# Stick-breaking attention: hi/lo float32r split of the softplus for the triangular matmul, in-place softplus buffer, and K rows staged in the V row buffer

A Trainium2 kernel in raw Bass, reviewed for correctness before it was run.

## The reference

~~~python
import jax, jax.numpy as jnp
from jax import lax
import numpy as np
D_MODEL = 1024
BATCH = 1
SEQ = 1024
DEPTH = 2
DEC_BATCH = 8
DEC_SEQ = 4
PAST_LEN = 256
PAGE_SIZE = 128
N_A_LAYERS = DEPTH // 2
N_B_LAYERS = DEPTH - N_A_LAYERS
SGU_CHUNK = 128
SGU_GROUPS = 8
SGU_GROUP_DIM = D_MODEL // SGU_GROUPS
N_HEADS = 16
HEAD_DIM = D_MODEL // N_HEADS
SB_BLOCK = 128
SB_BIAS_INIT = -8.0
D_FF = ((8 * D_MODEL // 3 + 255) // 256) * 256
NORM_EPS = 1e-6
kernel_name = 'yoco_sgu_stickbreaking_decode_step'
def rmsnorm(x, g):
    xf = x.astype(jnp.float32)
    r = lax.rsqrt(jnp.mean(xf * xf, axis=-1, keepdims=True) + NORM_EPS)
    return (xf * r).astype(x.dtype) * g
def swiglu(x, wg, wu, wd):
    return (jax.nn.silu(x @ wg) * (x @ wu)) @ wd
def sgu_mixer(xn, w_in, v_g, ws, bs, w_out, chunk_len):
    B, T, _ = xn.shape
    z = jax.nn.gelu(xn @ w_in, approximate=False)
    u, v = jnp.split(z, 2, axis=-1)
    v = rmsnorm(v, v_g)
    vc = v.reshape(B, T // chunk_len, chunk_len, SGU_GROUPS, SGU_GROUP_DIM)
    mask = jnp.tril(jnp.ones((chunk_len, chunk_len), dtype=bool))
    w = jnp.where(mask, ws[:, :chunk_len, :chunk_len], 0.0)
    s = jnp.einsum('gts,bnsgd->bntgd', w, vc) + bs[:, :chunk_len].T[None, None, :, :, None]
    y = (u * s.reshape(B, T, D_MODEL)) @ w_out
    return y, v
def stick_breaking(q, k, v, bias, q_pos, k_pos):
    z = jnp.einsum('bthd,bshd->bhts', q, k).astype(jnp.float32) * (HEAD_DIM ** -0.5) \
        + bias.astype(jnp.float32)[None, :, None, None]
    causal = k_pos[None, :] < q_pos[:, None]
    log_beta = jax.nn.log_sigmoid(z)
    log_rest = jnp.where(causal, jax.nn.log_sigmoid(-z), 0.0)
    after = lax.cumsum(log_rest, axis=3, reverse=True) - log_rest
    a = jnp.where(causal, jnp.exp(log_beta + after), 0.0)
    out = jnp.einsum('bhts,bshd->bthd', a, v.astype(jnp.float32))
    return out.astype(q.dtype)
def stick_breaking_prompt(q, k, v, bias):
    B, T, H, Dh = q.shape
    nb = T // SB_BLOCK
    qb = q.reshape(B, nb, SB_BLOCK, H, Dh).transpose(1, 0, 2, 3, 4)
    qpos = jnp.arange(T, dtype=jnp.int32).reshape(nb, SB_BLOCK)
    kpos = jnp.arange(T, dtype=jnp.int32)
    out = lax.map(lambda a: stick_breaking(a[0], k, v, bias, a[1], kpos), (qb, qpos))
    return out.transpose(1, 0, 2, 3, 4).reshape(B, T, H, Dh)
def shared_kv(h, kv_norm_g, w_k, w_v):
    B, T, _ = h.shape
    hn = rmsnorm(h, kv_norm_g)
    k = (hn @ w_k).reshape(B, T, N_HEADS, HEAD_DIM)
    v = (hn @ w_v).reshape(B, T, N_HEADS, HEAD_DIM)
    return k, v
def setup_inputs(seed: int = 0) -> dict:
    key = jax.random.key(seed)
    ks = jax.random.split(key, 24)
    n_pages = PAST_LEN // PAGE_SIZE
    n_used = DEC_BATCH * n_pages
    n_phys = (n_used * 5) // 4
    def w(k, shape, fan_in):
        return jax.random.normal(k, shape, jnp.float32) * (fan_in ** -0.5)
    def gain(k, shape):
        return 1.0 + 0.02 * jax.random.normal(k, shape, jnp.float32)
    perm = jax.random.permutation(ks[4], n_phys)[:n_used]
    page_table = perm.reshape(DEC_BATCH, n_pages).astype(jnp.int32)
    return {
        'x_prompt': jax.random.normal(ks[0], (BATCH, SEQ, D_MODEL), jnp.float32),
        'x_sample': jax.random.normal(ks[1], (DEC_BATCH, DEC_SEQ, D_MODEL), jnp.float32),
        'cache_k': jax.random.normal(ks[2], (n_phys, PAGE_SIZE, N_HEADS, HEAD_DIM), jnp.float32),
        'cache_v': jax.random.normal(ks[3], (n_phys, PAGE_SIZE, N_HEADS, HEAD_DIM), jnp.float32),
        'page_table': page_table,
        'norm_mix_g': gain(ks[5], (DEPTH, D_MODEL)),
        'a_w_in': w(ks[6], (N_A_LAYERS, D_MODEL, 2 * D_MODEL), D_MODEL),
        'a_v_g': gain(ks[7], (N_A_LAYERS, D_MODEL)),
        'a_ws': w(ks[8], (N_A_LAYERS, SGU_GROUPS, SGU_CHUNK, SGU_CHUNK), SGU_CHUNK),
        'a_bs': 1.0 + 0.02 * jax.random.normal(ks[9], (N_A_LAYERS, SGU_GROUPS, SGU_CHUNK), jnp.float32),
        'a_w_out': w(ks[10], (N_A_LAYERS, D_MODEL, D_MODEL), D_MODEL),
        'kv_norm_g': gain(ks[11], (D_MODEL,)),
        'w_k': w(ks[12], (D_MODEL, D_MODEL), D_MODEL),
        'w_v': w(ks[13], (D_MODEL, D_MODEL), D_MODEL),
        'b_w_q': w(ks[14], (N_B_LAYERS, D_MODEL, D_MODEL), D_MODEL),
        'b_sb_bias': SB_BIAS_INIT + 0.1 * jax.random.normal(ks[21], (N_B_LAYERS, N_HEADS), jnp.float32),
        'b_w_o': w(ks[15], (N_B_LAYERS, D_MODEL, D_MODEL), D_MODEL),
        'norm_ffn_g': gain(ks[16], (DEPTH, D_MODEL)),
        'w_gate': w(ks[17], (DEPTH, D_MODEL, D_FF), D_MODEL),
        'w_up': w(ks[18], (DEPTH, D_MODEL, D_FF), D_MODEL),
        'w_down': w(ks[19], (DEPTH, D_FF, D_MODEL), D_FF),
        'norm_final_g': gain(ks[20], (D_MODEL,)),
    }
def reference(x_prompt, x_sample, cache_k, cache_v, page_table, norm_mix_g, a_w_in, a_v_g, a_ws, a_bs,
              a_w_out, kv_norm_g, w_k, w_v, b_w_q, b_sb_bias, b_w_o, norm_ffn_g, w_gate, w_up, w_down,
              norm_final_g):
    B, T, _ = x_prompt.shape
    DB, L, _ = x_sample.shape
    past = page_table.shape[1] * cache_k.shape[1]
    h_p, h_s = x_prompt, x_sample
    sgu_states = []
    for layer in range(DEPTH):
        if layer < N_A_LAYERS:
            i = layer
            yp, _ = sgu_mixer(rmsnorm(h_p, norm_mix_g[layer]), a_w_in[i], a_v_g[i], a_ws[i], a_bs[i],
                              a_w_out[i], SGU_CHUNK)
            ys, v_rows = sgu_mixer(rmsnorm(h_s, norm_mix_g[layer]), a_w_in[i], a_v_g[i], a_ws[i], a_bs[i],
                                   a_w_out[i], L)
            sgu_states.append(v_rows)
        else:
            if layer == N_A_LAYERS:
                k_p, v_p = shared_kv(h_p, kv_norm_g, w_k, w_v)
                k_s, v_s = shared_kv(h_s, kv_norm_g, w_k, w_v)
                k_past = cache_k[page_table].reshape(DB, past, N_HEADS, HEAD_DIM)
                v_past = cache_v[page_table].reshape(DB, past, N_HEADS, HEAD_DIM)
                k_all = jnp.concatenate([k_past, k_s], axis=1)
                v_all = jnp.concatenate([v_past, v_s], axis=1)
                kpos_s = jnp.arange(past + L, dtype=jnp.int32)
                qpos_s = past + jnp.arange(L, dtype=jnp.int32)
            j = layer - N_A_LAYERS
            q_p = (rmsnorm(h_p, norm_mix_g[layer]) @ b_w_q[j]).reshape(B, T, N_HEADS, HEAD_DIM)
            yp = stick_breaking_prompt(q_p, k_p, v_p, b_sb_bias[j]).reshape(B, T, D_MODEL) @ b_w_o[j]
            q_s = (rmsnorm(h_s, norm_mix_g[layer]) @ b_w_q[j]).reshape(DB, L, N_HEADS, HEAD_DIM)
            ys = stick_breaking(q_s, k_all, v_all, b_sb_bias[j], qpos_s, kpos_s).reshape(DB, L, D_MODEL) @ b_w_o[j]
        h_p = h_p + yp
        h_s = h_s + ys
        h_p = h_p + swiglu(rmsnorm(h_p, norm_ffn_g[layer]), w_gate[layer], w_up[layer], w_down[layer])
        h_s = h_s + swiglu(rmsnorm(h_s, norm_ffn_g[layer]), w_gate[layer], w_up[layer], w_down[layer])
    y_prompt = rmsnorm(h_p, norm_final_g)
    y_sample = rmsnorm(h_s, norm_final_g)
    sgu_v_sample = jnp.stack(sgu_states, axis=0)
    return (y_prompt, y_sample, k_p, v_p, k_s, v_s, sgu_v_sample)
_drawn_inputs = setup_inputs
def setup_inputs(seed=0):
    import zlib
    import numpy as np
    out = dict(_drawn_inputs(seed))
    spreads = {}
    factors = {'cache_k': 6.479,
     'cache_v': 5.131,
     'a_v_g': 8.328,
     'a_bs': 4.701,
     'kv_norm_g': 7.724,
     'b_w_q': 4.004,
     'b_sb_bias': 8.0,
     'norm_ffn_g': 3.193,
     'norm_final_g': 8.565}
    for name, (base, spread) in spreads.items():
        noise = np.random.default_rng([zlib.crc32(name.encode()), seed]).standard_normal(out[name].shape)
        drawn = base * np.exp(spread * noise) if base else spread * noise
        out[name] = __import__('jax').numpy.asarray(drawn.astype(out[name].dtype))
    for name, factor in factors.items():
        out[name] = (out[name] * factor).astype(out[name].dtype)
    return out
~~~

## The kernel before

This version passed the check below.

Parts that the change does not touch are left out, as marked.

~~~python
from contextlib import ExitStack
import concourse.bass as bass
from concourse import mybir
P = 128
F32 = mybir.dt.float32
F32R = mybir.dt.float32r
I32 = mybir.dt.int32
ALU = mybir.AluOpType
ACT = mybir.ActivationFunctionType
D = 1024
KT = D // P
SEQ = 1024
DB, DL = 8, 4
RS = DB * DL
R = SEQ + RS
RT = SEQ // P
NC = 3
CH = R // NC
HEADS, HD = 16, 64
PAIRS = HEADS // 2
DFF = 2816
FT = DFF // P
FG = FT // 2
PAST, PAGE = 256, 128
PAGES = PAST // PAGE
EPS = 1e-6
TB = 512
SP_CAP = 40.0
MASKED = -float(2 ** 100)
Q_SGU, Q_WOUT = 0, 16
Q_FFN = [24, 24 + 6 * FG + 24 + 8]
Q_KQV = Q_FFN[0] + 6 * FG
Q_O = Q_KQV + 3 * PAIRS
Q_END = Q_FFN[1] + 6 * FG
T_SGU = 0
T_WOUT = T_SGU + 3 * KT
T_FFN = [T_WOUT + KT, 0]
T_KQV = T_FFN[0] + 4 * FG + 8 * FG
T_O = T_KQV + 3
T_FFN[1] = T_O + KT
T_END = T_FFN[1] + 12 * FG
X_LOAD = 0
X_NORM = [3 + 2 * RT + 1]
X_NORM.append(X_NORM[0] + NC)
X_VT = X_NORM[1] + NC
X_NORM.append(X_VT + 3 * KT)
X_NORM.append(X_NORM[2] + NC)
X_KV = X_NORM[3] + NC
X_ATT = X_KV + 6
X_NORM.append(X_ATT + 10 * PAIRS - 6)
X_Y = X_NORM[4] + NC
X_FINAL = X_Y + 3 * KT
# ... lines 53 to 75 left out
FREED = freed_by()
# ... lines 77 to 79 left out
UNITS = attention_units()
NU = len(UNITS)
LATER = [u for u, (b, j, e, c0) in enumerate(UNITS) if j > 0]
NL = len(LATER)
PROJ_AT = [0, 1, 2, 3, 4, 5, 16, 17, 18]
PAGE_AT = [6, 7, 8, 9]
K_ROWS_AT = [10, 11, 12]
V_ROWS_AT = [20, 21, 22]
S_START = 7
S_SCORES = [8, 9, 10, 11]
S_CAP, S_LOG, S_SOFT, S_LATER, S_VALUES = 11, 12, 13, 14, 15
OUT1_AT, OUT0_AT = 18, 2
PG = 4
Y_DVE = 5
SC = DB * 2 * DL
def lagging(p, c, s, lag):
    if s >= lag:
        return (p, c, s - lag) if s - lag < NU else None
    return (p - 1, 1 - c, s - lag + NU) if not isinstance(p, int) or p > 0 else None
def yoco_step(nc, x_prompt, x_sample, cache_k, cache_v, page_table, norm_mix_g, a_w_in, a_v_g, a_ws, a_bs, a_w_out,
              kv_norm_g, w_k, w_v, b_w_q, b_sb_bias, b_w_o, norm_ffn_g, w_gate, w_up, w_down, norm_final_g,
# ... lines 101 to 103 left out
    with ExitStack() as ctx:
        def sb(name, shape, dt=F32, where=ctx):
            return where.enter_context(nc.sbuf_tensor(name, shape, dt))
        def sem(name):
            return ctx.enter_context(nc.semaphore(name))
        h = sb("h", [P, KT, R])
        r_row = sb("r_row", [P, R])
        scratch = sb("scratch", [P, R])
        w_raw = sb("w_raw", [P, 2, D])
        w_hi = sb("w_hi", [P, 2, D], F32R)
        w_lo = sb("w_lo", [P, 2, D], F32R)
        ident = sb("ident", [P, P])
        ident_r = sb("ident_r", [P, P], F32R)
        neg_ones = sb("neg_ones", [P, P])
        neg_tri = sb("neg_tri", [P, P])
        mask_r = sb("mask_r", [P, P], F32R)
        gains = sb("gains", [P, 7 * KT])
        ones_col = sb("ones_col", [P, KT])
        eps = sb("eps", [P, 1])
        head_bias = sb("head_bias", [P, HEADS])
        pair_bias = sb("pair_bias", [P, 2, 2])
        r_col = sb("r_col", [P, RT + 1])
        inputs = ExitStack()
        in_hi = sb("in_hi", [P, KT, R], F32R, inputs)
        in_lo = sb("in_lo", [P, KT, R], F32R, inputs)
        with ExitStack() as sgu:
            ws_t = sb("ws_t", [P, KT, P], where=sgu)
            ws_s = sb("ws_s", [RS, KT, RS], where=sgu)
# ... lines 132 to 142 left out
            r_v = sb("r_v", [P, R], where=sgu)
        with ExitStack() as ffn:
            w_hi2 = sb("w_hi2", [P, 2, D], F32R, ffn)
            w_lo2 = sb("w_lo2", [P, 2, D], F32R, ffn)
            hid_hi = sb("hid_hi", [P, 2, 2, R], F32R, ffn)
            hid_lo = sb("hid_lo", [P, 2, 2, R], F32R, ffn)
            gate = sb("gate", [P, 2, R], where=ffn)
            up = sb("up", [P, 2, R], where=ffn)
        o_all = h
        with ExitStack() as att:
            k_t = sb("k_t", [P, 2, R], where=att)
            q_t = sb("q_t", [P, 2, R], where=att)
            k_row = sb("k_row", [P, RT + 1, P], where=att)
            vv_row = sb("vv_row", [P, 2, RT + 1, P], where=att)
            z_fn = sb("z_fn", [P, 2, TB], where=att)
            sp = sb("sp", [P, 3, TB], where=att)
            sp_sum = sb("sp_sum", [P, 2, 2, TB], where=att)
            a_t = sb("a_t", [P, 2, TB], where=att)
            k_page = sb("k_page", [P, DB * PAGES, P], where=att)
            k_page_t = sb("k_page_t", [P, 2, PG, P], where=att)
            v_page = sb("v_page", [P, DB * PAGES, P], where=att)
            q_blk = sb("q_blk", [P, DB, 2 * DL], where=att)
            s_fn = sb("s_fn", [P, 3, SC], where=att)
            s_sp = s_a = s_fn
            s_bias = sb("s_bias", [1, DB, 2, DL], where=att)
            s_mask = sb("s_mask", [RS, DB, 2, DL], where=att)
            page_ids = sb("page_ids", [1, DB * PAGES], I32, att)
        with ExitStack() as out_proj:
            h_kept = sb("h_kept", [P, KT, R], where=out_proj)
# ... lines 172 to 177 left out
        ps = ctx.enter_context(nc.psum_tensor("ps", [P, 6, TB], F32))
        aux = ctx.enter_context(nc.psum_tensor("aux", [P, 2, TB], F32))
# ... lines 180 to 203 left out
        y_ready = sem("y_ready")
        sgu_out = [sem("sgu_out0"), sem("sgu_out1")]
        silu_done = sem("silu_done")
        prod_done = sem("prod_done")
        hid_hi_done = sem("hid_hi_done")
        hid_ready = sem("hid_ready")
        bias_done = sem("bias_done")
        z_done = sem("z_done")
        m_done = sem("m_done")
        e_done = sem("e_done")
        l_done = sem("l_done")
        sp_done = sem("sp_done")
        sum_done = sem("sum_done")
        c_done = sem("c_done")
        a_done = sem("a_done")
        pv_done = sem("pv_done")
        o_out = sem("o_out")
        k_out = sem("k_out")
        v_out = sem("v_out")
        ids_in = sem("ids_in")
        chunk_done = sem("chunk_done")
        chunk_out = sem("chunk_out")
        s_mask_done = sem("s_mask_done")
        q_blk_zero = sem("q_blk_zero")
        q_blk_done = sem("q_blk_done")
# ... lines 229 to 236 left out
        s_ad = sem("s_ad")
        s_pv = sem("s_pv")
        s_out = sem("s_out")
        kept = sem("kept")
# ... lines 241 to 245 left out
        def tile_ps(t):
            return ps[:, 3 * (t % 2):3 * (t % 2) + 3, :]
        def chunks(ap):
            return ap.rearrange("p (c j) -> p c j", c=NC)
        def slot(q):
            for q0 in Q_FFN:
                if q0 <= q < q0 + 6 * FG and (q - q0) % 4 >= 2:
                    return w_hi2[:, (q - q0) % 2], w_lo2[:, (q - q0) % 2]
            return w_hi[:, q % 2], w_lo[:, q % 2]
        def as32(ap):
            return ap.bitcast(F32)
        w_in0, w_out0 = a_w_in[0], a_w_out[0]
# ... lines 258 to 360 left out
        def _(pool):
            gp = nc.gpsimd
            gp.memset(ident[:], 0.0)
            gp.memset(neg_ones[:], -1.0)
            gp.memset(neg_tri[:], -1.0)
            gp.memset(scratch[:, 0:P], 0.0)
            gp.memset(eps[:], EPS)
            gp.memset(ones_col[:], 1.0)
            gp.memset(ws_s[:], 0.0).then_inc(pool_const, 1)
            pool.wait_ge(pool_const, 1)
            gp.affine_select(out=ident[:], in_=ident[:], pattern=[[-1, P]], compare_op=ALU.not_equal, fill=1.0,
                             base=0, channel_multiplier=1)
            gp.affine_select(out=neg_tri[:], in_=neg_tri[:], pattern=[[-1, P]], compare_op=ALU.is_ge, fill=0.0,
                             base=0, channel_multiplier=1)
            gp.affine_select(out=scratch[:, 0:P], in_=scratch[:, 0:P], pattern=[[1, P]], compare_op=ALU.is_gt,
                             fill=MASKED, base=0, channel_multiplier=-1).then_inc(pool_const, 1)
            pool.wait_ge(pool_const, 2)
            gp.tensor_copy(ident_r[:], ident[:])
            gp.tensor_copy(mask_r[:], scratch[:, 0:P]).then_inc(pool_const, 1)
            for n in range(2):
                pool.wait_ge(aux_out, X_LOAD + 2 + n)
                part = ws_t[:, 4 * n:4 * n + 4, :]
                gp.affine_select(out=part, in_=part, pattern=[[0, 4], [1, P]], compare_op=ALU.is_ge, fill=0.0,
                                 base=0, channel_multiplier=-1).then_inc(ws_masked, 1)
            def split(q, step, i, par, gain, scaled, ring=2, used=tile_done):
                at = q + step * i
                half = at // 2 if isinstance(at, int) else q // 2 + (step // 2) * i
                pool.wait_ge(raw_in[par], 16 * (half + 1))
                if q >= 2:
                    f = FREED[q - ring]
                    pool.wait_ge(used, f if isinstance(i, int) and i == 0
                                 else f + (FREED[q - ring + step] - f) * i)
                raw = w_raw[:, par, :].rearrange("p (k m) -> p k m", k=KT)
                hi, lo = (x.rearrange("p (k m) -> p k m", k=KT) for x in slot(q))
                if gain is None:
                    one = ones_col[:].unsqueeze(2).to_broadcast([P, KT, P])
                    gp.tensor_tensor(hi, raw, one, ALU.mult).then_inc(w_hi_done, 1)
                else:
                    g8 = gains[:, KT * gain:KT * gain + KT].unsqueeze(2).to_broadcast([P, KT, P])
                    gp.tensor_tensor(hi, raw, g8, ALU.mult).then_inc(w_hi_done, 1)
                    gp.tensor_tensor(raw, raw, g8, ALU.mult).then_inc(w_scaled, 1)
                    pool.wait_ge(w_scaled, scaled)
                pool.wait_ge(w_hi_done, at + 1)
                gp.tensor_tensor(lo, raw, as32(hi), ALU.subtract).then_inc(w_ready, 1)
            scaled = 0
            pool.wait_ge(aux_out, X_LOAD + 1)
# ... lines 407 to 448 left out
            pool.wait_ge(sq_added, 4 * KT)
            gp.memset(s_mask[:], 0.0).then_inc(s_mask_done, 1)
            pool.wait_ge(s_mask_done, 1)
            gp.affine_select(out=s_mask[:], in_=s_mask[:], pattern=[[DL, DB], [0, 2], [1, DL]], compare_op=ALU.is_gt,
# ... lines 453 to 465 left out
            pool.wait_ge(o_out, 2 * PAIRS)
            pool.wait_ge(k_out, 32 * PAIRS)
            pool.wait_ge(v_out, 32 * PAIRS)
            for n in range(KT):
                gp.tensor_tensor(h_kept[:, n, :], as32(in_hi[:, n, :]), as32(in_lo[:, n, :]), ALU.add)\
# ... lines 471 to 476 left out
        def _(pe):
# ... lines 478 to 498 left out
            def row_sums(event):
                pe.wait_ge(sq_added, KT * (event + 1))
                for c in range(NC):
                    x = X_NORM[event] + c
                    aux_free(x)
                    mm(aux[:, x % 2, 0:CH], neg_ones[:], scratch[:, c * CH:c * CH + CH],
                       start=True, stop=True).then_inc(aux_done, 1)
            def to_rows(src, x, par):
                for rnd in range(3):
# ... lines 508 to 553 left out
            def spatial(g, par, t, tpar):
# ... lines 555 to 561 left out
                mm(out[:, SEQ:R], v_row[0:RS, par, RT, :], w32.rearrange("p o t -> p (o t)"),
                   start=True, stop=True).then_inc(tile_done, 1)
            pe.wait_ge(ws_masked, 2)
            pe.wait_ge(ws_s_in, 16 * DB)
# ... lines 566 to 584 left out
            def ffn(layer, first_input, event):
                t0, q0 = T_FFN[layer], Q_FFN[layer]
                def down(t, g, g_at, buf, q, slab, with_result=False):
                    pe.wait_ge(hid_ready, FT * layer + 2 * g_at + 2)
                    pe.wait_ge(w_ready, q + 2)
                    for n in range(KT):
# ... lines 591 to 593 left out
                        for f in range(2):
                            hi, lo = slot(slab + f)
                            for m, (w, x) in enumerate(((hi, hid_hi), (hi, hid_lo), (lo, hid_hi))):
                                for c in range(NC):
                                    last = mm(out[:, c, 0:CH], w[:, ns], x[:, buf, f, c * CH:c * CH + CH],
                                              start=(f == 0 and m == 0), stop=(f == 1 and m == 2))
                        last.then_inc(tile_done, 1)
                        if with_result and n >= 2:
                            result_to_rows(n - 2)
                project(t0, 0, q0, q0, first_input)
# ... lines 604 to 615 left out
            pj = aux[:, 0, 0:CH]
            zs = ps[:, 5, 0:3 * SC]
            os_ = ps[:, 5, 3 * SC:4 * SC]
            def scores(p, c, u):
                b, j, e, c0 = UNITS[u]
                z = ps[:, u % 4, c0:TB]
                rows = slice(HD * e, HD * e + HD)
                if u >= 4 or not isinstance(p, int) or p > 0:
                    pe.wait_ge(a_done, NU * p + u - 3)
                diag = P * j >= TB * b
                last = mm(z, k_t[rows, c, P * j:P * j + P], q_t[rows, c, TB * b + c0:TB * b + TB],
                          start=True, stop=not diag, skip_group_check=True)
                if diag:
                    last = mm(z[:, 0:P], ident_r[:], mask_r[:], start=False, stop=True, skip_group_check=True)
                last.then_inc(z_done, 1)
            def take_later(p, c, u):
                b, j, e, c0 = UNITS[u]
                bank = ps[:, u % 4, :]
                pe.wait_ge(sp_done, NU * p + u + 1)
                if u >= 2 and UNITS[u - 2][0] == b:
                    c1 = UNITS[u - 2][3]
                    pe.wait_ge(sum_done, NL * p + LATER.index(u - 2) + 1)
                    mm(bank[:, c1:TB], neg_ones[:], sp_sum[:, e, (j + 1) % 2, c1:TB],
                       start=False, stop=False, skip_group_check=True)
                mm(bank[:, c0:TB], neg_tri[:], sp[:, u % 3, c0:TB], start=False, stop=True,
                   skip_group_check=True).then_inc(c_done, 1)
            def values(p, c, u):
                b, j, e, c0 = UNITS[u]
                pe.wait_ge(a_done, NU * p + u + 1)
                first = u < 2 or UNITS[u - 2][0] != b
                if u == 0:
                    pe.wait_ge(aux_out, X_ATT + 10 * p)
                if first and (u > 0 or not isinstance(p, int) or p > 0):
                    pe.wait_ge(o_out, 2 * p + (1 - b))
                mm(ps[HD * e:HD * e + HD, 4, c0:TB], vv_row[:, c, j, HD * e:HD * e + HD],
                   a_t[:, u % 2, c0:TB], start=first, stop=(j == 0),
                   skip_group_check=True).then_inc(pv_done, 1)
            def rows_round(src, x, rnd):
                pe.wait_ge(aux_out, x)
                if rnd < 2:
                    for i in range(4):
                        at = (4 * rnd + i) * P
                        last = nc.tensor.transpose(tr[:, i * P:i * P + P], src[:, at:at + P], ident[:])
                else:
                    last = nc.tensor.transpose(tr[0:RS, 0:P], src[:, SEQ:R], ident[:])
                last.then_inc(aux_done, 1)
            def sample_scores(p, c, rnd):
                pe.wait_ge(aux_out, X_ATT + 10 * p + rnd + 1)
                for i in range(PG):
                    b, j = divmod(PG * rnd + i, PAGES)
                    at = j * SC + b * 2 * DL
                    last = mm(zs[:, at:at + 2 * DL], k_page_t[:, rnd % 2, i, :], q_blk[:, b, :],
                              start=False, stop=False, skip_group_check=True)
                if rnd == 3:
                    last = mm(zs[0:RS, 2 * SC:3 * SC], k_t[:, c, SEQ:R], q_blk[:].rearrange("p b l -> p (b l)"),
                              start=False, stop=False, skip_group_check=True)
                last.then_inc(s_scored, 1)
            def extras(p, c, s, more):
                if more and s in PROJ_AT:
                    r = PROJ_AT.index(s)
                    n, chunk = divmod(r, NC)
                    q = Q_KQV + 3 * (p + 1) + n
                    if chunk == 0:
                        pe.wait_ge(w_ready, q + 1)
                    if r > 0 or not isinstance(p, int) or p > 0:
                        pe.wait_ge(chunk_out, 9 * p + r)
                    hi, lo = slot(Q_KQV + 3 * (c + 1) + n)
# ... lines 683 to 715 left out
                if s == S_LATER:
# ... lines 717 to 722 left out
                    mm(zs[0:RS, 2 * SC:3 * SC], neg_tri[0:RS, 0:RS], s_sp[0:RS, 2, :], start=False, stop=True,
                       skip_group_check=True).then_inc(s_c, 1)
                if s == S_VALUES:
                    pe.wait_ge(s_ad, p + 1)
                    pe.wait_ge(vp_in, 16 * DB * PAGES * (p + 1))
                    mm(os_, vv_row[0:RS, c, RT, :], s_a[0:RS, 2, :], start=True, stop=False, skip_group_check=True)
                    for n in range(DB * PAGES):
                        b, j = divmod(n, PAGES)
                        at = b * 2 * DL
                        last = mm(os_[:, at:at + 2 * DL], v_page[:, n, :], s_a[:, j, at:at + 2 * DL],
                                  start=False, stop=(n == DB * PAGES - 1), skip_group_check=True)
                    last.then_inc(s_pv, 1)
            def pair(p, c, more=True):
                for s in range(NU + (0 if more else 3)):
                    if s < NU:
# ... lines 738 to 769 left out
            mm(aux[0:RS, X_FINAL % 2, RT:RT + 1], scratch[:, SEQ:R], neg_ones[:, 0:1],
               start=True, stop=True).then_inc(aux_done, 1)
        @block.scalar
        def _(act):
# ... lines 774 to 785 left out
            def rows_out(x, par, dst):
                for rnd in range(3):
                    act.wait_ge(aux_done, x + rnd + 1)
                    bank = aux[:, (par + rnd) % 2, :]
                    if rnd < 2:
                        nc.scalar.copy(dst[:, 4 * rnd:4 * rnd + 4, :],
                                       bank.rearrange("p (c m) -> p c m", c=4)).then_inc(aux_out, 1)
                    else:
                        nc.scalar.copy(dst[0:RS, RT, :], bank[0:RS, 0:P]).then_inc(aux_out, 1)
            def high(k, src, slot_k):
                nc.scalar.copy(in_hi[:, slot_k, :], src).then_inc(hi_done, 1)
# ... lines 797 to 869 left out
            def result_rows_out(n):
                for rnd in range(3):
# ... lines 872 to 874 left out
                    if rnd < 2:
                        nc.scalar.copy(y_row[:, 4 * rnd:4 * rnd + 4, n * P:n * P + P],
                                       bank.rearrange("p (c m) -> p c m", c=4)).then_inc(aux_out, 1)
                    else:
                        nc.scalar.copy(ys_row[:, n * P:n * P + P], bank[0:RS, 0:P]).then_inc(aux_out, 1)
            def ffn(layer, event, last):
                t0 = T_FFN[layer]
# ... lines 882 to 905 left out
                    if n < KT:
                        squares(40 + n, h[:, n, :], gate[:, n % 2, :], tile_out, t0 + 12 * FG - 8 + n + 1)
                    if n >= 1:
                        result_rows_out(n - 1)
            for n in range(2):
                act.wait_ge(sgu_out[n], 16 * KT // 2)
            ffn(0, 2, False)
            rms(3)
            tr = aux[:, 1, :]
            zs = ps[:, 5, 0:3 * SC]
            def exp_part(p, c, u):
                b, j, e, c0 = UNITS[u]
                z = z_fn[:, u % 2, c0:TB]
                act.wait_ge(m_done, NU * p + u + 1)
                fn(z, z, ACT.Exp).then_inc(e_done, 1)
            def log_part(p, c, u):
                b, j, e, c0 = UNITS[u]
                z = z_fn[:, u % 2, c0:TB]
                act.wait_ge(e_done, NU * p + u + 1)
                fn(z, z, ACT.Ln, bias=1.0).then_inc(l_done, 1)
            def weights(p, c, u):
                b, j, e, c0 = UNITS[u]
                if u >= 2 or not isinstance(p, int) or p > 0:
                    act.wait_ge(pv_done, NU * p + u - 1)
                act.wait_ge(c_done, NU * p + u + 1)
                fn(a_t[:, u % 2, c0:TB], ps[:, u % 4, c0:TB], ACT.Exp, bias=pair_bias[:, c, e:e + 1])\
                    .then_inc(a_done, 1)
            def rows_round_out(x, rnd, dst):
                act.wait_ge(aux_done, x + 1)
                if rnd < 2:
                    nc.scalar.copy(dst[:, 4 * rnd:4 * rnd + 4, :],
                                   tr.rearrange("p (c m) -> p c m", c=4)).then_inc(aux_out, 1)
                else:
                    nc.scalar.copy(dst[0:RS, RT, :], tr[0:RS, 0:P]).then_inc(aux_out, 1)
            def write_rows(p, x, src, to_prompt, to_sample, written):
                act.wait_ge(aux_out, x + 1)
                act.dma_start(rows_of(to_prompt[:, ds(p * P, P)]), src[:, 0:RT, :]).then_inc(written, 16)
                act.dma_start(to_sample[:, ds(p * P, P)], src[0:RS, RT, :]).then_inc(written, 16)
            def extras(p, c, s, more):
                if s in PAGE_AT:
                    rnd = PAGE_AT.index(s)
                    if rnd >= 2:
                        act.wait_ge(s_scored, 4 * p + rnd - 1)
                    elif not isinstance(p, int) or p > 0:
                        act.wait_ge(s_scored, 4 * p)
                    act.wait_ge(aux_done, X_ATT + 10 * p + rnd + 1)
                    nc.scalar.copy(k_page_t[:, rnd % 2], tr.rearrange("p (c m) -> p c m", c=4)).then_inc(aux_out, 1)
                if more and s in K_ROWS_AT:
                    rnd = K_ROWS_AT.index(s)
                    x = X_ATT + 10 * p + 4 + rnd
                    if rnd == 0:
                        act.wait_ge(k_out, 32 * (p + 1))
                    rows_round_out(x, rnd, k_row)
                    if rnd == 2:
                        write_rows(p + 1, x, k_row, kp2, ks2, k_out)
                if more and s in V_ROWS_AT:
                    rnd = V_ROWS_AT.index(s)
                    x = X_ATT + 10 * p + 7 + rnd
                    if rnd == 0 and (not isinstance(p, int) or p > 0):
                        act.wait_ge(v_out, 32 * p)
                        act.wait_ge(pv_done, NU * p)
                        act.wait_ge(s_pv, p)
                    rows_round_out(x, rnd, vv_row[:, 1 - c])
                    if rnd == 2:
                        write_rows(p + 1, x, vv_row[:, 1 - c], vp2, vs2, v_out)
                if s == S_LOG:
                    act.wait_ge(s_m, p + 1)
                    fn(s_fn[:], s_fn[:], ACT.Exp).then_inc(s_e, 1)
                    act.wait_ge(s_e, p + 1)
                    fn(s_fn[:], s_fn[:], ACT.Ln, bias=1.0).then_inc(s_l, 1)
                if s == S_LATER:
                    act.wait_ge(s_c, p + 1)
                    fn(s_a[:].rearrange("p j n -> p (j n)"), zs, ACT.Exp).then_inc(s_ad, 1)
            def pair(p, c, more=True):
                for s in range(NU + (0 if more else 2)):
                    if s < NU:
                        if s == 0:
                            act.wait_ge(bias_done, p + 1)
                        exp_part(p, c, s)
                    for lag, work in ((2, weights), (0, log_part)):
                        at = lagging(p, c, s, lag) if lag or s < NU else None
                        if at is not None:
                            work(*at)
                    extras(p, c, s, more)
            for rnd in range(3):
                rows_round_out(X_KV + rnd, rnd, k_row)
            write_rows(0, X_KV + 2, k_row, kp2, ks2, k_out)
            for rnd in range(3):
                rows_round_out(X_KV + 3 + rnd, rnd, vv_row[:, 0])
            write_rows(0, X_KV + 5, vv_row[:, 0], vp2, vs2, v_out)
            nc.scalar.preload_act_table_set("natural_log_exp_and_others")
            pair(0, 0)
            with act.Fori(0, (PAIRS - 2) // 2) as i:
                for c in range(2):
                    pair(2 * i + c + 1, 1 - c)
            pair(PAIRS - 1, 1, more=False)
            act.wait_ge(o_out, 2 * PAIRS)
            act.wait_ge(s_out, PAIRS)
            for n in range(KT):
                act.wait_ge(kept, n + 1)
                high(0, o_all[:, n, :], n)
            residual(T_O, 32, o_sq, T_O + KT)
            ffn(1, 4, True)
            act.wait_ge(aux_done, X_FINAL + 1)
            fn(r_col[:, 0:RT], aux[:, X_FINAL % 2, 0:RT], ACT.Sqrt, bias=eps[:, 0:1], scale=-1.0 / D)
# ... lines 1011 to 1021 left out
        def _(dve):
            vec = nc.vector
            def low(k, src, slot_k):
                dve.wait_ge(hi_done, k + 1)
                vec.tensor_tensor(in_lo[:, slot_k, :], src, as32(in_hi[:, slot_k, :]), ALU.subtract)\
                    .then_inc(in_ready, 1)
            def add_squares(k, buf, first):
# ... lines 1029 to 1031 left out
                else:
                    dve.wait_ge(sq_added, k)
                    vec.tensor_tensor(scratch[:], scratch[:], buf, ALU.add).then_inc(sq_added, 1)
            def row_scale(event, dst):
                dve.wait_ge(aux_out, X_NORM[event] + NC)
# ... lines 1037 to 1061 left out
            def gated(g, par, t, tpar):
# ... lines 1063 to 1066 left out
                vec.tensor_tensor(vg[:, 0:SEQ].rearrange("p (c t) -> p c t", t=P),
                                  s[:, 0:SEQ].rearrange("p (c t) -> p c t", t=P),
                                  bg.to_broadcast([P, RT, P]), ALU.add).then_inc(s_added, 1)
                vec.tensor_tensor(vg[:, SEQ:R].rearrange("p (b t) -> p b t", t=DL),
                                  s[:, SEQ:R].rearrange("p (b t) -> p b t", t=DL),
                                  bg[:, :, 0:DL].to_broadcast([P, DB, DL]), ALU.add).then_inc(tile_out, 1)
                dve.wait_ge(tile_out, t + 1)
                dve.wait_ge(s_added, g + 1)
# ... lines 1075 to 1083 left out
            for g in range(KT):
                low(8 + g, v_all[:, g, :], g)
            def residual(t0, k0, buf, first_in, old=h, early=False):
                for n in range(KT):
                    dve.wait_ge(tile_done, t0 + n + 1)
                    vec.tensor_tensor(chunks(h[:, n, :]), chunks(old[:, n, :]), ps[:, 3 * (n % 2):3 * (n % 2) + 3, 0:CH],
                                      ALU.add).then_inc(tile_out, 1)
                    if first_in is None:
                        dve.wait_ge(tile_out, t0 + n + 1)
# ... lines 1093 to 1100 left out
                elif first_in is not None:
                    for n in range(KT):
                        low(first_in + n, h[:, n, :], n)
                add_squares(k0 + KT - 1, buf[:, (KT - 1) % 2, :], False)
            residual(T_WOUT, 16, ev, 16)
            def ffn(layer, event, first_in):
                t0 = T_FFN[layer]
                row_scale(event, r_row)
                def hidden(t, f, buf, ff):
# ... lines 1110 to 1114 left out
                    dve.wait_ge(hid_hi_done, FT * layer + f + 1)
                    vec.tensor_tensor(hid_lo[:, buf, ff, :], up[:, ff, :], as32(hid_hi[:, buf, ff, :]),
                                      ALU.subtract).then_inc(hid_ready, 1)
                for ff in range(2):
                    hidden(t0 + 2 * ff, ff, 0, ff)
                with dve.Fori(0, (FG - 1) // 2) as i:
                    for c in range(2):
                        for ff in range(2):
                            hidden(t0 + 4 + 24 * i + 12 * c + 2 * ff, 2 + 4 * i + 2 * c + ff, (c + 1) % 2, ff)
                        for n in range(KT):
                            dve.wait_ge(tile_done, t0 + 8 + 24 * i + 12 * c + n + 1)
                            vec.tensor_tensor(chunks(h[:, n, :]), chunks(h[:, n, :]),
                                              ps[:, 3 * (n % 2):3 * (n % 2) + 3, 0:CH], ALU.add).then_inc(tile_out, 1)
                residual(t0 + 12 * FG - 8, 24 if layer == 0 else 40, gate, first_in, early=layer == 0)
            for n in range(2):
                dve.wait_ge(sgu_out[n], 16 * KT // 2)
            ffn(0, 2, 24)
            row_scale(3, r_row)
            zs = ps[:, 5, 0:3 * SC]
            def capped(p, c, u):
                b, j, e, c0 = UNITS[u]
                if u >= 2 or not isinstance(p, int) or p > 0:
                    dve.wait_ge(sp_done, NU * p + u - 1)
                dve.wait_ge(z_done, NU * p + u + 1)
                vec.tensor_scalar(z_fn[:, u % 2, c0:TB], ps[:, u % 4, c0:TB], pair_bias[:, c, e:e + 1], SP_CAP,
                                  ALU.add, ALU.min).then_inc(m_done, 1)
            def softplus(p, c, u):
                b, j, e, c0 = UNITS[u]
                later = not isinstance(p, int) or p > 0
                if u >= 3 or later:
                    dve.wait_ge(c_done, NU * p + u - 2)
                dve.wait_ge(l_done, NU * p + u + 1)
                vec.scalar_tensor_tensor(sp[:, u % 3, c0:TB], ps[:, u % 4, c0:TB], pair_bias[:, c, e:e + 1],
                                         z_fn[:, u % 2, c0:TB], ALU.add, ALU.max).then_inc(sp_done, 1)
                if u not in LATER:
                    return
                first = u < 2 or UNITS[u - 2][0] != b
                new = sp_sum[:, e, j % 2, :]
                if u >= 2 or later:
                    dve.wait_ge(c_done, NU * p + u - 1)
                dve.wait_ge(sp_done, NU * p + u + 1)
                c1 = TB if first else UNITS[u - 2][3]
                if not first:
                    dve.wait_ge(sum_done, NL * p + LATER.index(u - 2) + 1)
                    last = vec.tensor_tensor(new[:, c1:TB], sp_sum[:, e, (j + 1) % 2, c1:TB], sp[:, u % 3, c1:TB],
                                             ALU.add)
                if c1 > c0:
                    last = vec.tensor_copy(new[:, c0:c1], sp[:, u % 3, c0:c1])
                last.then_inc(sum_done, 1)
            def out(p, b):
                u = max(v for v in range(NU) if UNITS[v][0] == b)
                dve.wait_ge(pv_done, NU * p + u + 1)
                vec.tensor_copy(o_all[:, ds(p, 1), b * TB:b * TB + TB].rearrange("p o r -> p (o r)"),
                                ps[:, 4, :]).then_inc(o_out, 1)
            def extras(p, c, s, more):
                if more and s in PROJ_AT:
                    r = PROJ_AT.index(s)
                    n, chunk = divmod(r, NC)
                    cols = slice(chunk * CH, chunk * CH + CH)
                    dst = (k_t[:, 1 - c, cols], q_t[:, 1 - c, cols], scratch[:, cols])[n]
                    if r == 0 and (not isinstance(p, int) or p > 0):
                        dve.wait_ge(z_done, NU * p)
                        dve.wait_ge(s_scored, 4 * p)
                    if r == 6:
                        dve.wait_ge(aux_done, X_ATT + 10 * p)
                    dve.wait_ge(chunk_done, 9 * p + r + 1)
                    if n == 1:
                        vec.scalar_tensor_tensor(dst, aux[:, 0, 0:CH], HD ** -0.5, r_row[:, cols], ALU.mult,
                                                 ALU.mult).then_inc(chunk_out, 1)
                    else:
                        vec.tensor_tensor(dst, aux[:, 0, 0:CH], r_row[:, cols], ALU.mult).then_inc(chunk_out, 1)
                if s == S_CAP:
                    dve.wait_ge(s_scored, 4 * p + 4)
                    vec.tensor_scalar(s_fn[:].rearrange("p j n -> p (j n)"), zs, SP_CAP, None, ALU.min)\
                        .then_inc(s_m, 1)
                if s == S_SOFT:
                    dve.wait_ge(s_l, p + 1)
                    vec.tensor_tensor(s_sp[:].rearrange("p j n -> p (j n)"), zs,
                                      s_fn[:].rearrange("p j n -> p (j n)"), ALU.max).then_inc(s_spd, 1)
                if s == S_VALUES:
                    dve.wait_ge(s_pv, p + 1)
                    for e in range(2):
                        rows = slice(HD * e, HD * e + HD)
# ... lines 1198 to 1203 left out
                if s == OUT0_AT and (not isinstance(p, int) or p > 0):
                    out(p - 1, 0)
            def pair(p, c, more=True):
                if not isinstance(p, int) or p > 0:
                    dve.wait_ge(chunk_out, 9 * p)
                    dve.wait_ge(s_scored, 4 * p)
                vec.tensor_copy(pair_bias[:, c, :], head_bias[:, ds(2 * p, 2)]).then_inc(bias_done, 1)
                for e in range(2):
                    rows = slice(HD * e, HD * e + HD)
# ... lines 1213 to 1253 left out
_INS = ['x_prompt', 'x_sample', 'cache_k', 'cache_v', 'page_table', 'norm_mix_g', 'a_w_in', 'a_v_g', 'a_ws', 'a_bs',
        'a_w_out', 'kv_norm_g', 'w_k', 'w_v', 'b_w_q', 'b_sb_bias', 'b_w_o', 'norm_ffn_g', 'w_gate', 'w_up',
        'w_down', 'norm_final_g']
_OUTS = [(1, SEQ, D), (DB, DL, D), (1, SEQ, HEADS, HD), (1, SEQ, HEADS, HD), (DB, DL, HEADS, HD),
         (DB, DL, HEADS, HD), (1, DB, DL, D)]
def kernel(**inputs):
# ... lines 1260 to 1264 left out
    for name in _INS:
        a = _np.ascontiguousarray(inputs[name])
        arrays[f"in_{name}_dram"] = a
        args.append(nc.dram_tensor(f"in_{name}_dram", a.shape, mybir.dt.from_np(a.dtype), kind="ExternalInput").ap())
    for i, shape in enumerate(_OUTS):
        args.append(nc.dram_tensor(f"out_{i}_dram", shape, F32, kind="ExternalOutput").ap())
# ... lines 1271 to 1274 left out
~~~

## The change

The triangular matmul that subtracts the later keys' softplus moves from fp32 to float32r. Each softplus tile is split into `sp_hi` and `sp_lo`, and both parts are multiplied by an exact `neg_tri_r`. To pay for the new buffers, the capped score, its exponential and its logarithm are computed in place in the three-slot `sp`, which removes `z_fn`. The next pair's K rows are staged in the idle half of `vv_row` before its V rows, which removes `k_row`.

~~~diff
--- before.py
+++ after.py
@@ -115,8 +115,9 @@
         ident = sb("ident", [P, P])
         ident_r = sb("ident_r", [P, P], F32R)
         neg_ones = sb("neg_ones", [P, P])
         neg_tri = sb("neg_tri", [P, P])
+        neg_tri_r = sb("neg_tri_r", [P, P], F32R)
         mask_r = sb("mask_r", [P, P], F32R)
         gains = sb("gains", [P, 7 * KT])
         ones_col = sb("ones_col", [P, KT])
         eps = sb("eps", [P, 1])
@@ -151,12 +152,12 @@
         o_all = h
         with ExitStack() as att:
             k_t = sb("k_t", [P, 2, R], where=att)
             q_t = sb("q_t", [P, 2, R], where=att)
-            k_row = sb("k_row", [P, RT + 1, P], where=att)
             vv_row = sb("vv_row", [P, 2, RT + 1, P], where=att)
-            z_fn = sb("z_fn", [P, 2, TB], where=att)
             sp = sb("sp", [P, 3, TB], where=att)
+            sp_hi = sb("sp_hi", [P, 2, TB], F32R, att)
+            sp_lo = sb("sp_lo", [P, 2, TB], F32R, att)
             sp_sum = sb("sp_sum", [P, 2, 2, TB], where=att)
             a_t = sb("a_t", [P, 2, TB], where=att)
             k_page = sb("k_page", [P, DB * PAGES, P], where=att)
             k_page_t = sb("k_page_t", [P, 2, PG, P], where=att)
@@ -212,8 +213,10 @@
         m_done = sem("m_done")
         e_done = sem("e_done")
         l_done = sem("l_done")
         sp_done = sem("sp_done")
+        sp_hi_done = sem("sp_hi_done")
+        sp_split = sem("sp_split")
         sum_done = sem("sum_done")
         c_done = sem("c_done")
         a_done = sem("a_done")
         pv_done = sem("pv_done")
@@ -375,8 +378,9 @@
             gp.affine_select(out=scratch[:, 0:P], in_=scratch[:, 0:P], pattern=[[1, P]], compare_op=ALU.is_gt,
                              fill=MASKED, base=0, channel_multiplier=-1).then_inc(pool_const, 1)
             pool.wait_ge(pool_const, 2)
             gp.tensor_copy(ident_r[:], ident[:])
+            gp.tensor_copy(neg_tri_r[:], neg_tri[:])
             gp.tensor_copy(mask_r[:], scratch[:, 0:P]).then_inc(pool_const, 1)
             for n in range(2):
                 pool.wait_ge(aux_out, X_LOAD + 2 + n)
                 part = ws_t[:, 4 * n:4 * n + 4, :]
@@ -630,15 +634,17 @@
                 last.then_inc(z_done, 1)
             def take_later(p, c, u):
                 b, j, e, c0 = UNITS[u]
                 bank = ps[:, u % 4, :]
-                pe.wait_ge(sp_done, NU * p + u + 1)
+                pe.wait_ge(sp_split, NU * p + u + 1)
                 if u >= 2 and UNITS[u - 2][0] == b:
                     c1 = UNITS[u - 2][3]
                     pe.wait_ge(sum_done, NL * p + LATER.index(u - 2) + 1)
                     mm(bank[:, c1:TB], neg_ones[:], sp_sum[:, e, (j + 1) % 2, c1:TB],
                        start=False, stop=False, skip_group_check=True)
-                mm(bank[:, c0:TB], neg_tri[:], sp[:, u % 3, c0:TB], start=False, stop=True,
+                mm(bank[:, c0:TB], neg_tri_r[:], sp_hi[:, u % 2, c0:TB], start=False, stop=False,
+                   skip_group_check=True)
+                mm(bank[:, c0:TB], neg_tri_r[:], sp_lo[:, u % 2, c0:TB], start=False, stop=True,
                    skip_group_check=True).then_inc(c_done, 1)
             def values(p, c, u):
                 b, j, e, c0 = UNITS[u]
                 pe.wait_ge(a_done, NU * p + u + 1)
@@ -914,14 +920,14 @@
             tr = aux[:, 1, :]
             zs = ps[:, 5, 0:3 * SC]
             def exp_part(p, c, u):
                 b, j, e, c0 = UNITS[u]
-                z = z_fn[:, u % 2, c0:TB]
+                z = sp[:, u % 3, c0:TB]
                 act.wait_ge(m_done, NU * p + u + 1)
                 fn(z, z, ACT.Exp).then_inc(e_done, 1)
             def log_part(p, c, u):
                 b, j, e, c0 = UNITS[u]
-                z = z_fn[:, u % 2, c0:TB]
+                z = sp[:, u % 3, c0:TB]
                 act.wait_ge(e_done, NU * p + u + 1)
                 fn(z, z, ACT.Ln, bias=1.0).then_inc(l_done, 1)
             def weights(p, c, u):
                 b, j, e, c0 = UNITS[u]
@@ -953,19 +959,22 @@
                 if more and s in K_ROWS_AT:
                     rnd = K_ROWS_AT.index(s)
                     x = X_ATT + 10 * p + 4 + rnd
                     if rnd == 0:
-                        act.wait_ge(k_out, 32 * (p + 1))
-                    rows_round_out(x, rnd, k_row)
+                        if not isinstance(p, int) or p > 0:
+                            act.wait_ge(v_out, 32 * p)
+                            act.wait_ge(pv_done, NU * p)
+                            act.wait_ge(s_pv, p)
+                        else:
+                            act.wait_ge(k_out, 32)
+                    rows_round_out(x, rnd, vv_row[:, 1 - c])
                     if rnd == 2:
-                        write_rows(p + 1, x, k_row, kp2, ks2, k_out)
+                        write_rows(p + 1, x, vv_row[:, 1 - c], kp2, ks2, k_out)
                 if more and s in V_ROWS_AT:
                     rnd = V_ROWS_AT.index(s)
                     x = X_ATT + 10 * p + 7 + rnd
-                    if rnd == 0 and (not isinstance(p, int) or p > 0):
-                        act.wait_ge(v_out, 32 * p)
-                        act.wait_ge(pv_done, NU * p)
-                        act.wait_ge(s_pv, p)
+                    if rnd == 0:
+                        act.wait_ge(k_out, 32 * (p + 2))
                     rows_round_out(x, rnd, vv_row[:, 1 - c])
                     if rnd == 2:
                         write_rows(p + 1, x, vv_row[:, 1 - c], vp2, vs2, v_out)
                 if s == S_LOG:
@@ -987,10 +996,10 @@
                         if at is not None:
                             work(*at)
                     extras(p, c, s, more)
             for rnd in range(3):
-                rows_round_out(X_KV + rnd, rnd, k_row)
-            write_rows(0, X_KV + 2, k_row, kp2, ks2, k_out)
+                rows_round_out(X_KV + rnd, rnd, vv_row[:, 1])
+            write_rows(0, X_KV + 2, vv_row[:, 1], kp2, ks2, k_out)
             for rnd in range(3):
                 rows_round_out(X_KV + 3 + rnd, rnd, vv_row[:, 0])
             write_rows(0, X_KV + 5, vv_row[:, 0], vp2, vs2, v_out)
             nc.scalar.preload_act_table_set("natural_log_exp_and_others")
@@ -1132,28 +1141,34 @@
             row_scale(3, r_row)
             zs = ps[:, 5, 0:3 * SC]
             def capped(p, c, u):
                 b, j, e, c0 = UNITS[u]
-                if u >= 2 or not isinstance(p, int) or p > 0:
-                    dve.wait_ge(sp_done, NU * p + u - 1)
+                if u >= 3 or not isinstance(p, int) or p > 0:
+                    if (u - 3) % NU in LATER:
+                        dve.wait_ge(sum_done, NL * p + (LATER.index(u - 3) + 1 if u >= 3 else
+                                                        LATER.index(u - 3 + NU) + 1 - NL))
+                    else:
+                        dve.wait_ge(sp_split, NU * p + u - 2)
                 dve.wait_ge(z_done, NU * p + u + 1)
-                vec.tensor_scalar(z_fn[:, u % 2, c0:TB], ps[:, u % 4, c0:TB], pair_bias[:, c, e:e + 1], SP_CAP,
+                vec.tensor_scalar(sp[:, u % 3, c0:TB], ps[:, u % 4, c0:TB], pair_bias[:, c, e:e + 1], SP_CAP,
                                   ALU.add, ALU.min).then_inc(m_done, 1)
             def softplus(p, c, u):
                 b, j, e, c0 = UNITS[u]
                 later = not isinstance(p, int) or p > 0
-                if u >= 3 or later:
-                    dve.wait_ge(c_done, NU * p + u - 2)
+                full, hi = sp[:, u % 3, c0:TB], sp_hi[:, u % 2, c0:TB]
                 dve.wait_ge(l_done, NU * p + u + 1)
-                vec.scalar_tensor_tensor(sp[:, u % 3, c0:TB], ps[:, u % 4, c0:TB], pair_bias[:, c, e:e + 1],
-                                         z_fn[:, u % 2, c0:TB], ALU.add, ALU.max).then_inc(sp_done, 1)
+                vec.scalar_tensor_tensor(full, ps[:, u % 4, c0:TB], pair_bias[:, c, e:e + 1], full,
+                                         ALU.add, ALU.max).then_inc(sp_done, 1)
+                if u >= 2 or later:
+                    dve.wait_ge(c_done, NU * p + u - 1)
+                dve.wait_ge(sp_done, NU * p + u + 1)
+                vec.tensor_copy(hi, full).then_inc(sp_hi_done, 1)
+                dve.wait_ge(sp_hi_done, NU * p + u + 1)
+                vec.tensor_tensor(sp_lo[:, u % 2, c0:TB], full, as32(hi), ALU.subtract).then_inc(sp_split, 1)
                 if u not in LATER:
                     return
                 first = u < 2 or UNITS[u - 2][0] != b
                 new = sp_sum[:, e, j % 2, :]
-                if u >= 2 or later:
-                    dve.wait_ge(c_done, NU * p + u - 1)
-                dve.wait_ge(sp_done, NU * p + u + 1)
                 c1 = TB if first else UNITS[u - 2][3]
                 if not first:
                     dve.wait_ge(sum_done, NL * p + LATER.index(u - 2) + 1)
                     last = vec.tensor_tensor(new[:, c1:TB], sp_sum[:, e, (j + 1) % 2, c1:TB], sp[:, u % 3, c1:TB],
~~~

## The check

The check is the build for the chip, then a run in the instruction-level simulator with its race detector on. The run must end, and the outputs must be finite and agree with the reference within bounds. The ways it can end:

A. it passes
B. a data race: two accesses to the same memory (SBUF, PSUM or DRAM) that nothing orders, a PSUM bank conflict among them
C. a semaphore race: a wait that different increments can meet, or an increment or clear that is not ordered with a wait and can change what the wait sees
D. deadlock or hang: instructions wait on each other for ever, whether the build finds the cycle, the simulator stops, or the run times out
E. NaN or inf turns up in an output or on the way
F. wrong values: finite, but they differ from the reference by more than the check allows
G. a read of memory that was never written or still holds another tile's data, or an access out of bounds
H. the build refuses the kernel: no space, an operand or instruction that the hardware rules do not allow, or a check of the builder such as low-precision accumulation
I. the chip stops the program with an error

## The review, before the run

The waits are consistent with 24 units per pair: b=1 with j 7..0, then b=0 with j 3..0, two heads each. That gives NU=24 and NL=20, and LATER omits units 14, 15, 22 and 23. `attention_units` is not shown.

**`sp`, three slots, in place.** DVE `capped` writes, ACT runs Exp and Ln after `m_done` and `e_done`, and DVE `softplus` rewrites after `l_done`. PE no longer reads `sp`, so the last readers of unit u-3 are DVE's subtract and, for LATER units, its sum.
- `capped` waits for `sum_done` or `sp_split` of unit u-3.
- Across pairs, u=0 maps to unit 21: index 19, and 19+1-20=0, so the wait is `NL*p`.
- u=1 and u=2 map to units 22 and 23, giving `sp_split` at NU*p-1 and NU*p. All are exact.
- `sum_done` comes after the subtract on the same engine.
- 24 is divisible by 2, 3 and 4, so slots line up across pairs.

**`sp_hi`, `sp_lo`, two slots.** PE reads them in `take_later` after `sp_split`. DVE refills slot u%2 after `dve.wait_ge(c_done, NU * p + u - 1)`, which is `take_later(u-2)`. The same wait still protects `sp_sum`. `sp_done` orders the copy after the max, and `sp_hi_done` orders the subtract after the copy.

**Deadlock.** LATER units already waited for `c_done` of u-2 at this point. Only units 14, 15, 22 and 23 become stricter, by one unit. The old `capped` wait on `softplus(u-2)` means that instruction was already issued, so a wait on u-3 cannot point forward. PE needs `sp_split(u-2)` to finish `take_later(u-2)`, and DVE issued that earlier.

**PSUM.** `sp_split` follows the DVE read of `ps[:, u % 4]`, so PE still writes after that read. `c_done` sits on the second float32r matmul. Both accumulate with `start=False` onto the scores, as the mask matmul does.

**`vv_row` as K staging.** For p>0, the first K round waits for `v_out` 32p, `pv_done` NU*p and `s_pv` p. These cover the DMA and both PE reads of pair p-1, the half's previous owner. PE's last values for that pair lag by three steps, well before step 10. Pair 0 finds its own K rows in half 1 and waits for `k_out` 32. V rows then wait for `k_out` 32(p+2), which equals everything issued so far. `v_out` 32p with pair p's DMAs possibly in flight is an older pattern that already passed; only its position moved. The totals of 32*PAIRS still hold for the pool.

**Space and aliases.** The attention block loses 4608+4096 bytes and gains 8192. The persistent `neg_tri_r` adds 512, so the attention peak is unchanged at about 212,664 bytes of about 208 KiB. The FFN peak becomes about 204,920. The SGU block grows by 512 bytes and is partly hidden, which leaves a small doubt. `h_kept` now covers `sp` and part of `sp_hi`. The pool waits for all `o_out`, which follows `pv_done`, `a_done`, `c_done` and the splits.

**Constants.** `neg_tri_r` is copied before the increment on `mask_r`, like `ident_r`. Its values 0 and -1 are exact. The sample path keeps the fp32 `neg_tri`.

**Numerics.** Masked entries give softplus 0, so hi and lo are 0. The two-part split leaves roughly fp32-level error, and `sp_sum` uses the unsplit value. Every range read, `c0:TB` or `c1:TB`, was written.

**Least trusted place.** `vec.tensor_copy(hi, full)` must round on output to float32r. The weight split uses a multiply by ones and the input split uses a ScalarE copy. The earlier `tensor_copy` into F32R handled only exact values, so it proves nothing about rounding. If the copy kept all bits, `lo` would be zero and the matmul could lose accuracy. Conversion on write to the output dtype is the likelier behaviour, as `in_lo` relies on it.

Chances: A 82%, B 5%, C 2%, D 3%, E 1%, F 3%, G 1%, H 3%, I 0%.

Forecast: A

## The result

The version passed the check.

## Why

The build, the race detector and the value comparison all passed, so no access was reported unordered and the values stayed within bounds. No variant with a part left out is shown. The slips named below are derived from the code and not run. The unit counts assume 24 units per pair, 20 of them with j > 0, because `attention_units` is left out.

**`sp` in place, three slots.** Capping, Exp, Ln and the final max are chained by `m_done`, `e_done` and `l_done`. Before a slot is refilled, `capped` waits for the last reader of unit u-3. That is `sum_done` where unit u-3 feeds the running sum, otherwise `sp_split`. At u=0 of a later pair, the predecessor is unit 21, at index 19 in `LATER`, so the wait is `NL*p + 19 + 1 - 20`, which is `NL*p`. Units 1 and 2 wait for `sp_split` at `NU*p - 1` and `NU*p`. Using `sp_split` for every unit would not itself have covered the running sum's read, which DVE issues after the subtract.

**`sp_hi` and `sp_lo`, two slots.** PE reads them after `pe.wait_ge(sp_split, NU * p + u + 1)`. DVE refills after `dve.wait_ge(c_done, NU * p + u - 1)`, which means `take_later(u-2)` has finished with the same slot. `c_done` sits on the second of the two float32r matmuls, so it covers both reads. The old threshold, `u - 2`, names only unit u-3. It would still have been covered indirectly: ACT issues `log_part(u)` after `weights(u-2)`, which waits for `c_done` of unit u-2, and DVE waits for `l_done` of unit u. The new threshold states the order at the refill itself, without relying on ACT's order of work. Leaving `sp_done` in `take_later` would have let PE read before the split.

**No cycle.** `softplus(u)` needs `take_later(u-2)`, which needs `sp_split(u-2)`. DVE issues that earlier. Units with j > 0 already had this wait in the passing version; only units 14, 15, 22 and 23 became stricter.

**`vv_row` as K staging.** For p > 0, the first K round waits for `v_out`, `pv_done` and `s_pv` of the half's previous owner. Pair 0 takes `act.wait_ge(k_out, 32)`, because its half still holds the first K rows. The V rounds wait for `act.wait_ge(k_out, 32 * (p + 2))`. One write before the loop plus one per pair through pair p makes exactly 32(p+2) issued, so every K transfer has left the half. A threshold of 32(p+1) could have let V rows overwrite K rows still being stored. PE starts reading V for the next pair at `X_ATT + 10 * p`, after all ten rounds, the V rounds last.

**Space.** The attention block loses 4608 bytes for `k_row` and 4096 for `z_fn`. It gains 8192 for the split buffers, and `neg_tri_r` adds 512 outside it. The two sides both come to 8704, so `sp_sum` and everything after it in the attention block keep their addresses if buffers are placed in the order declared. The visible declarations sum to 212,664 bytes per partition, against the roughly 208 KiB (212,992) that the Trainium skill's page "SBUF — State Buffer" gives as usable. By that figure, keeping either removed buffer would not have fitted.

**Numerics.** `neg_tri_r` holds only 0 and -1. The low part is the full value minus the high part as stored, so hi and lo together recover it apart from the rounding of lo. The running sum still uses the unsplit `sp`.

The pass does not show whether `vec.tensor_copy(hi, full)` rounds to float32r or keeps all bits. Either could be consistent with values inside the bounds.

## On a chip

The code waits for `v_out` at 32p when 32(p+1) may have been issued. The Trainium skill's page "DMA: Bandwidth & Descriptors" says that increments of a later transfer sharing a semaphore can fill the count before the earlier data has landed; the wait predates this change, but it now guards K staging ten steps earlier in the pair. How the chip rounds a VectorE copy into float32r, and therefore how accurate the split is there, rests on nothing shown.

## The review in hindsight

The forecast was right. It rested on working out the `capped` waits with numbers, including the wrap from one pair to the next (19+1-20=0 at u=0), and matching `c_done` at u-1 to the two-slot split buffers. The count of `k_out` against everything issued closed the other large risk, that V rows overwrite K rows on their way out. The deadlock argument was sound: it used the old `capped` wait on unit u-2 as proof of issue order in lines that are left out.

The least trusted place, rounding in `vec.tensor_copy(hi, full)`, did not break the check, but the pass does not show how that copy rounds.

The review accepted `v_out` at 32p because the pattern had already passed. The check raised nothing against it, though that says nothing about a chip. Its space figures agree with a recount of the visible declarations: 212,664 bytes for attention and 204,920 for the FFN.

## What to carry to other kernels

When a buffer is split, merged or given a second use, list its last reader again for every slot, and recompute each wait threshold at the first units of a later trip, where the index wraps. When two streams share a staging buffer, the wait before the second fill should cover every transfer issued for the first out of the slot being refilled, as `32 * (p + 2)` does here. A DMA wait below the issued total deserves separate thought for a chip, since the skill's DMA page says a later transfer can fill the count. In a nearly full SBUF, balance the bytes removed against the bytes added, block by block.
